# A change to a kernel

A Trainium2 kernel in raw Bass. Each change is traced through the code before it is run; then its result is given, and at the end why.

## The inputs

From the reference program:

~~~python
D_MODEL = 1024
BATCH = 1
SEQ = 256
DEPTH = 2
N_MIXERS = 2
HEAD_DIM = 64
N_HEADS = D_MODEL // HEAD_DIM
ATTN_WIDTH = N_HEADS * HEAD_DIM
ROPE_THETA = 10000.0
NORM_EPS = 1e-6
NSA_KV_HEADS = 2
NSA_GROUP = N_HEADS // NSA_KV_HEADS
NSA_KV_WIDTH = NSA_KV_HEADS * HEAD_DIM
NSA_BRANCHES = 3
CMP_LEN = 32
CMP_STRIDE = 16
CMP_HIDDEN = 256
SLC_LEN = 64
SLC_TOP = 16
WIN_LEN = 512
NSA_IN = ATTN_WIDTH + 6 * NSA_KV_WIDTH + ATTN_WIDTH + NSA_BRANCHES * N_HEADS
SLC_Q_BLOCK = 32
WIN_Q_BLOCK = 128
DIL_PATTERNS = ((128, 1), (512, 4), (2048, 16))
DIL_GROUP_HEADS = (N_HEADS - 2 * (N_HEADS // 3), N_HEADS // 3, N_HEADS // 3)
DIL_IN = 4 * ATTN_WIDTH
DIL_Q_BLOCK = 32
DEPTH_2 = 1
CONV_A_WIDTH = 512
CONV_A_K = 3
DN_HEADS = 8
DN_DK = 128
DN_DV = 128
DN_CONV_K = 5
CHUNK = 64
DN_QK = DN_HEADS * DN_DK
DN_VW = DN_HEADS * DN_DV
N_BRANCH = 2
D_FF = 2816
N_MOD = 9
EPS = 1e-6
IN_COLS = sum(SPLIT_SIZES)
SPLIT_OFFSETS = tuple(int(v) for v in np.cumsum(SPLIT_SIZES)[:-1])
def setup_inputs(seed=0):
    out = dict(first_inputs(seed))
    for name, value in second_inputs(seed + 1).items():
        if name != "x":
            out[name + "_2"] = value
    return out
def setup_inputs(seed=0):
    import zlib
    import numpy as np
    out = dict(_drawn_inputs(seed))
    spreads = {}
    factors = {'norm_g': 3.882,
     'ada_b': 3.415,
     'nsa_pe_k': 8.0,
     'nsa_pe_v': 7.076,
     'nsa_ck_w1': 3.04,
     'nsa_ck_w2': 2.987,
     'norm_ffn1_2': 5.51,
     'norm_mix_2': 2.919,
     'a_log_fwd_2': 2.958,
     'dn_norm_2': 63.535,
     'norm_ffn2_2': 21.918,
     'norm_final_2': 8.697}
    for name, (base, spread) in spreads.items():
        noise = np.random.default_rng([zlib.crc32(name.encode()), seed]).standard_normal(out[name].shape)
        drawn = base * np.exp(spread * noise) if base else spread * noise
        out[name] = jnp.asarray(drawn.astype(out[name].dtype))
    for name, factor in factors.items():
        out[name] = (out[name] * factor).astype(out[name].dtype)
    return out
~~~

## The kernel

This version passes the check below. Parts that the changes do not touch are left out, as marked.

~~~python
# ... lines 1 to 3 stand in the diff
from concourse import mybir
P = 128
T = 256
TT = T // P
D = 1024
KC = D // P
NH, DH = 16, 64
G, HG = 2, 8
SCALE = DH ** -0.5
# ... lines 13 to 26 left out
AX = mybir.AxisListType.X
CHUNKS = 2
UNIT = 512 * CHUNKS
RING = 6
# ... lines 31 to 33 left out
SUMS = 4
FFN_ADAS = {"ffn1": {j: 15 + j for j in range(1, 9)}, "ffn2": {1: 28, 2: 29}}
TOGETHER = {n: range(a, a + 4) for a in (6, 12, 24) for n in range(a, a + 4)}
# ... lines 37 to 39 left out
NORMED = (("dil", 0), ("ffn1_up", 0), ("qkv", 0), ("ffn2_up", 0))
BESIDE = (("nsa", 5), ("dil", 6), ("dil", 7))
Z_OUT = {"nsa": (4, 5), "dil": (6, 7)}
EARLY_Z, EARLY_Z_PAIR = ("nsa", 4), 1
HP = 4
BEHIND = 20
CMP_ADA = (4, 4, 4)
DIL_MASK = ((0, 6, "window"), (6, 11, 4), (11, 16, 16))
N_LEVELS = 6
HALF = P // 2
LINE = 512
def constants():
    p = np.arange(P)
    parts, where, at = [], {}, 0
# ... lines 54 to 80 left out
    row, col = p[:, None] % HALF, np.arange(HALF)[None, :]
# ... lines 82 to 92 left out
    add("four_rows", (p[:, None] % 32) == np.arange(G * NCMP)[None, :])
# ... lines 94 to 100 stand in the diff
        self.count = {"split": 0, "pe": 0, "ada": 0}
        self.outputs = {}
# ... lines 103 to 108 stand in the diff
            first = len(self.units)
            consumer = {"ada": "ada", "pe": "pe", "gemm": "split", "ada_mix": None, "beside": None,
                        "beside_more": None}[kind]
            for i, dmas in enumerate(lots):
# ... lines 113 to 120 stand in the diff
                self.count[consumer] += 1
            units = list(range(first, len(self.units)))
# ... lines 123 to 129 left out
            elif kind in ("beside", "beside_more"):
                for name in dict.fromkeys(key):
# ... lines 132 to 138 stand in the diff
                self.outputs[key] = (len(self.freers), units)
                self.add_output(key, freers, last)
# ... lines 141 to 144 left out
        for stage, j, units in ((*key, units) for key, (_, units) in self.outputs.items()):
# ... lines 146 to 150 left out
        for u, (_, consumer, _) in enumerate(self.units):
# ... lines 152 to 157 left out
        if key in BESIDE:
# ... lines 159 to 166 left out
        last[pair] = len(self.freers) - 1
    def free_count(self, eng, tt, o):
        return sum(eng in f[tt] for f in self.freers[:o + 1])
def column_units(w, width_cols, kc_total, kc=CHUNKS):
    lots = []
    for k0 in range(0, kc_total, kc):
        kn = min(kc, kc_total - k0)
        dmas, at = [], 0
        for ap, c0, cn in w:
            dmas.append((ap[k0 * P:(k0 + kn) * P, c0:c0 + cn].rearrange("(k p) n -> p k n", p=P), kn, width_cols, at, cn))
# ... lines 177 to 183 stand in the diff
Z_AT = 3 * CONV_A + QKV
BA_AT = Z_AT + DN_HEADS * DN_D
GATE_W = 416
def first_stages(A):
    both = {0: ("dve", "act"), 1: ("dve", "act")}
# ... lines 189 to 194 left out
    def ada(n):
        src = (ada0, ada1, a2)[min(n // 6, 2)]
        c = 512 * (n - 6 * min(n // 6, 2))
        return ("ada", ("ada", n), column_units([(src, c, 512)], 512, KC), None)
    def gemm(stage, j, ap, c, n, freers, kc=KC):
        return ("gemm", (stage, j), column_units([(ap, c, n)], n, kc), freers)
    order = (0, 0, 3, 0, 0, 1, 3, 1, 1, 1, 3, 2, 2, 3, 2, 2)
    lots = {n: iter(ada(n)[2]) for n in range(4)}
    s = [("ada_mix", order, [next(lots[n]) for n in order], None)]
    kw_gates = ("gemm", ("nsa", 3), column_units([(w, 1536, 256), (w, 2816, 48)], 304, KC), both)
    def beside(outputs, adas, lead):
        big = [(key, dmas) for key, ap, c in outputs for dmas in column_units([(ap, c, 512)], 512, KC)]
        small = [(("ada", n), dmas) for n in adas for dmas in ada(n)[2]]
        order = []
        for i, unit in enumerate(big):
            order += [unit] + small[lead * i:lead * (i + 1)]
        return ("beside", [key for key, _ in order], [dmas for _, dmas in order], act)
# ... lines 212 to 221 stand in the diff
        (stage, j), *small = keys
        units = column_units([(dw, 512 * j, 512)], 512, KC)
# ... lines 224 to 248 left out
    both = {0: ("dve", "act"), 1: ("dve", "act")}
# ... lines 250 to 282 left out
        self.eng, self.sem, self.n = eng, sem, 0
# ... lines 284 to 291 left out
def build(nc, A, const_ap, out, last_block=2):
    ctx = ExitStack()
    with ctx:
        def sb(name, shape, dtype=F32):
            return ctx.enter_context(nc.sbuf_tensor(name, shape, dtype))
        def sem(name):
            return ctx.enter_context(nc.semaphore(name))
# ... lines 299 to 302 left out
        ident, ones = C("ident"), C("ones")
        c_act = sb("c_act", [P, 2 * KC])
# ... lines 305 to 314 stand in the diff
        lhs_hi = sb("lhs_hi", [P, KC, T], F32R)
        lhs_lo = sb("lhs_lo", [P, KC, T], F32R)
        ring = sb("ring", [P, RING, UNIT])
# ... lines 318 to 334 left out
        bank = [ctx.enter_context(nc.psum_tensor(f"bank{i}", [P, 512], F32))[:, :] for i in range(8)]
# ... lines 336 to 352 left out
        landed = [sem(f"landed{i}") for i in range(RING)]
        pe_units = sem("pe_units")
# ... lines 355 to 359 left out
        ada_units = sem("ada_units")
# ... lines 361 to 370 left out
        const_in = sem("const_in")
# ... lines 372 to 381 stand in the diff
        half_squared, squared = sem("half_squared"), sem("squared")
# ... lines 383 to 394 left out
        plan = Plan(stages)
# ... lines 396 to 409 left out
        stream_end = {"dve": None, "act": None, "pool": None}
        chain = {}
        def await_unit(eng, u):
            eng.wait_ge(landed[u % RING], plan.arrive[u])
        def stream_to(who, last):
            eng = ENG[who]
            if stream_end[who] is not None:
                last = min(last, stream_end[who])
            while streamed[who] <= last:
                u = streamed[who]
                streamed[who] += 1
                dmas, consumer, v = plan.units[u]
                if consumer == "split":
                    n = dmas[0][1] * dmas[0][2]
                    raw, hi, lo = ring[:, u % RING, 0:n], w_hi[:, v % SPLIT, 0:n], w_lo[:, v % SPLIT, 0:n]
                    if who == "act":
                        await_unit(eng, u)
                        if v >= SPLIT:
                            eng.wait_ge(hi_used, v - SPLIT + 1)
                            e, ordinal = plan.rest_of[plan.split_units[v - SPLIT]]
                            eng.wait_ge(lo_ready[e], ordinal + 1)
                        eng.copy(hi, raw).then_inc(hi_ready, 1)
                    elif who == plan.rest_of[u][0]:
                        eng.wait_ge(hi_ready, v + 1)
                        if v >= SPLIT:
                            eng.wait_ge(parts_used, v - SPLIT + 1)
                        eng.tensor_tensor(lo, raw, hi.bitcast(F32), ALU.subtract).then_inc(lo_ready[who], 1)
                elif consumer == "ada" and who == "dve":
                    n = plan.ada_at[u]
                    part = plan.outputs["ada", n][1].index(u)
                    if part == 0 and n >= SUMS:
                        ada_collect_up_to(COLLECTED_BEFORE.get(n, n))
                    for kk in range(CHUNKS * part, CHUNKS * (part + 1)):
                        ada_step(n, kk)
        def stream_ahead(who, stage, j, more=1):
# ... lines 445 to 447 left out
        def gemm(pe, stage, j, left, ready, n, kc_total=KC):
            for _ in gemm_steps(pe, stage, j, left, ready, n, kc_total):
                pass
        def gemm_steps(pe, stage, j, left, ready, n, kc_total=KC, by_tile=0, hi_first=False):
# ... lines 452 to 545 left out
        def await_turns_read(eng, name, banks):
# ... lines 547 to 549 left out
            for e in ("dve", "act"):
                last = [b for b in banks if turn_reader(name, b) == e]
                if last:
                    eng.wait_ge(turn_read[e], turn_count(name, last[-1]))
        def ada_step(n, kk):
# ... lines 555 to 569 stand in the diff
                    dve.wait_ge(ada_units, plan.units[u][2])
                else:
                    link.wait()
                ins = dve.scalar_tensor_tensor(acc, w, s, acc, ALU.mult, ALU.add)
            if k < CHUNKS - 1:
# ... lines 575 to 582 stand in the diff
                assert all(plan.units[v][1] != "ada" and plan.rest_of.get(v, "-")[0] != "dve"
                           for v in range(streamed["dve"], u))
                streamed["dve"] = u + 1
        def sum_columns(n):
            if n in TOGETHER:
                return bank[7][:, 4 * (n % 6):4 * (n % 6) + 4]
            return bank[n] if n < SUMS else bank[7]
        def ada_sum(pe, n):
# ... lines 591 to 597 stand in the diff
                for c in range(4):
# ... lines 599 to 610 stand in the diff
            for i, u in enumerate(plan.outputs["ada", n][1]):
                if not first <= i < last:
                    continue
                await_unit(pe, u)
                for c in range(4):
                    for k in range(CHUNKS):
                        kk = CHUNKS * i + k
                        at = k * 512 + c * P
# ... lines 619 to 644 stand in the diff
                dve.tensor_tensor(mod_shift[:, layer, half], sums, bias, ALU.add).then_inc(mod_ready, 1)
# ... lines 646 to 652 stand in the diff
            else:
                row = gate_row[:, layer % 2, 512 * (part % 2):512 * (part % 2) + 512]
                half_ffn = 0.5 if layer in (2, 4) else 1.0
                dve.tensor_scalar(row, bank[6][:, :], half_ffn, None, ALU.mult).then_inc(mod_ready, 1)
# ... lines 657 to 693 left out
        def norm0_left_act(act):
            for b in range(4):
                act.wait_ge(turn_read["dve"], turn_count("norm0", b))
                left_round(act, left_tmp[:, b % 2, :], lhs_pair(b)[0])
        RESIDUALS = ("nsa_out", "dil_out", "ffn1_down", "mix_out", "ffn2_down")
        A_HALF, B_HALF = slice(0, 512), slice(512, D)
        def stat_at(layer, field, tt, gained=False):
            return stat[:, 6 if gained else layer + 1, field, tt:tt + 1]
        def residual_half_dve(dve, layer):
            stage = RESIDUALS[layer]
            for tt in range(TT):
# ... lines 705 to 711 stand in the diff
# ... lines 712 to 723 left out
        def residual_tile_dve(dve, layer, tt):
# ... lines 725 to 731 stand in the diff
# ... lines 732 to 739 left out
        def square(act, layer, tt, half, gained=False):
# ... lines 741 to 789 left out
        def norm_turn(pe, layer, tt, h):
# ... lines 791 to 799 left out
# ... lines 800 to 806 stand in the diff
# ... lines 807 to 855 left out
        def into_norm(pe, layer, left, ready, kc_total=KC):
# ... lines 857 to 896 left out
        nsa = Space()
# ... lines 898 to 928 left out
        class Attention:
            def __init__(self, name, space, probsT, items):
# ... lines 931 to 944 left out
                self.exp_done = sem(name + "_exp_done")
# ... lines 946 to 949 left out
            def results(self, grp):
                free = bank[0] if grp == self.groups - 1 else bank[4 + grp % 2]
                return free.rearrange("p (t h d) -> p t h d", t=TT, h=HP)
            def pe(self, pe, products, n_products, lead=0):
                n, done = len(self.items), 0
                for p in range(self.steps + 2):
                    for part in range(4):
                        if part == 0 and p < self.steps:
                            self.scores(pe, p)
                        j = 2 * p - 2 + part // 2
                        if part % 2 == 0 and 0 <= j < n:
                            self.turn_probs(pe, j)
                        if part % 2 == 1 and 0 <= j - 2 < n:
                            self.weigh_values(pe, j - 2)
                        behind = 4 * (p - lead) + part + 1
                        while done * 4 * (self.steps - lead) < n_products * behind and done < n_products:
                            next(products)
                            done += 1
            def scores(self, pe, p):
# ... lines 969 to 971 left out
                for i, (q, k, _, _) in enumerate(pair):
                    pe.matmul(bank[i][:, 0:P], q(0), k()[:, 0:P], start=True, stop=True)
                for i, (q, k, _, _) in enumerate(pair):
                    pe.matmul(bank[i][:, P:3 * P], q(1), k(), start=True, stop=True).then_inc(self.scored, 1)
            def turn_probs(self, pe, j):
                pe.wait_ge(self.exp_done, j + 1)
                if j >= 2:
                    pe.wait_ge(self.probsT_ready[j % 2], j // 2)
                for b in range(3):
                    mm = pe.transpose(bank[2 + j % 2][:, b * P:(b + 1) * P],
                                      self.probs[:, j % 2, b * P:(b + 1) * P], ident)
                mm.then_inc(self.probs_turned, 1)
# ... lines 984 to 993 left out
            def dve(self, dve, link, weigh, beside, last_masked, first_half):
                n = len(self.items)
                for p in range(self.steps + 2):
                    if p < self.steps:
                        for i in (2 * p, 2 * p + 1):
                            self.mask(dve, i)
                        dve.wait_ge(self.masked_done, 2 * p + 2)
                        dve.tensor_scalar(self.bias[:, 2 * p:2 * p + 2, :], self.top[:, 2 * p:2 * p + 2, :], -SCALE, None,
                                          ALU.mult).then_inc(self.bias_ready, 1)
                        beside(2 * p)
                        if p == self.steps - 1:
                            last_masked()
                    if 0 <= 2 * p - 1 < n:
                        self.copy_turned(dve, 2 * p - 1)
                    if p == self.steps:
                        first_half()
                    if p < self.steps:
                        beside(2 * p + 1)
                    if p >= 3 and p % 2 == 1:
                        weigh((p - 3) // 2)
# ... lines 1014 to 1037 left out
            def exps(self, act, i):
# ... lines 1039 to 1043 left out
                act.activation(pr[:, P:3 * P], m[:, P:3 * P], ACT.Exp, bias=self.bias[:, i, 1:2],
                               scale=SCALE, accum_out=self.den[:, i, 1:2]).then_inc(self.exp_done, 1)
            def reciprocal(self, dve, g, link):
                dve.wait_ge(self.exp_done, HP * (g + 1))
                link(dve.reciprocal(self.rden[:, g, :, :],
                                    self.den[:, HP * g:HP * (g + 1), :].rearrange("p h t -> p t h")))
        def beside_products(pe, stage, js, ready, pause):
            for i, j in enumerate(js):
# ... lines 1052 to 1057 stand in the diff
            hh = HG * g + h
# ... lines 1059 to 1061 left out
        nsa_att = Attention("nsa_att", Space(0), nsa_probsT, [nsa_item(kT, v, g, h) for g in range(G)
# ... lines 1063 to 1066 left out
        hidden_act, hidden_spread = sem("hidden_act"), sem("hidden_spread")
# ... lines 1068 to 1107 left out
        def nsa_dve(dve, link):
# ... lines 1109 to 1143 left out
            rope_parts(dve, ("nsa", 0), lambda tt: gemm_bank("nsa", 0, tt)[:, :], 8)
# ... lines 1145 to 1158 stand in the diff
            for c in range(2):
                src = hidT[:, 1, c, :].rearrange("p (g n) -> p g n", g=G)
                for g in range(G):
# ... lines 1162 to 1168 stand in the diff
                dve.tensor_copy(k_pair[rows_of, :, odd * NCMP:(odd + 1) * NCMP],
# ... lines 1170 to 1202 left out
            if turn_reader("pc") == "dve":
                n = HG * NCMP
# ... lines 1205 to 1211 stand in the diff
                dve.tensor_tensor(nsa_o[:, tt, HG * g:HG * g + HG, :],
# ... lines 1213 to 1218 stand in the diff
                gt = gates.rearrange("p t (h b) -> p t h b", b=3)[:, :, HG * g + h:HG * g + h + HP, branch]
                link(dve.tensor_tensor(nsa_att.weight[:, grp, :, :], nsa_att.rden[:, grp, :, :], gt, ALU.mult))
                dve.wait_ge(nsa_att.pv_done, HP * (grp + 1))
# ... lines 1222 to 1224 left out
                dve.tensor_tensor(o_part[:, grp % 2, :, :, :], nsa_att.results(grp),
                                  weight.broadcast_to([P, TT, HP, DH]), ALU.mult).then_inc(nsa_att.pv_read, 1)
            out_units = plan.outputs["nsa_out", 0][1]
            def gated(half):
                c = slice(512 * half, 512 * half + 512)
                await_z(dve, "nsa", half)
# ... lines 1231 to 1241 stand in the diff
            dve.wait_ge(nsa_att.pv_read, last + 1)
            link(dve.tensor_tensor(o, o, o_part[:, last % 2, :, :, :], ALU.add))
            turned_left_dve(dve, "nsa_o", range(2))
            stream_to("dve", out_units[0])
            dve.wait_ge(o_added, last)
            gated(1)
# ... lines 1248 to 1253 left out
        def nsa_act(act):
# ... lines 1255 to 1271 left out
            def hidden_parts(kv):
                act.wait_ge(pe_units, plan.units[plan.outputs["cmp", kv][1][-1]][2] + 1)
                act.copy(hid_parts[:, kv, :], bank[6 + kv][:, 0:CMP_HIDDEN]).then_inc(hid_copied, 1)
            def hidden_rows(kv):
                act.wait_ge(hid_turned, kv + 1)
# ... lines 1277 to 1283 stand in the diff
                    act.copy(q_plain[:, tt, 8 * j:8 * j + 8, :], gemm_bank("nsa", j, tt).rearrange(
# ... lines 1285 to 1290 left out
            stream_end["act"] = None
            hidden_parts(1)
# ... lines 1293 to 1299 stand in the diff
            act.activation(p_cmp, s_cmp, ACT.Exp, scale=SCALE).then_inc(cmp_exp, 1)
# ... lines 1301 to 1345 left out
        def nsa_pool(pool):
# ... lines 1347 to 1351 left out
            for grp in range(nsa_att.groups - 1):
# ... lines 1353 to 1355 left out
                pool.wait_ge(nsa_att.pv_read, grp + 1)
# ... lines 1357 to 1360 left out
                pool.tensor_tensor(o, o, o_part[:, grp % 2, :, :, :], ALU.add).then_inc(o_added, 1)
# ... lines 1362 to 1374 stand in the diff
            pe.wait_ge(o_ready, ready + 2)
            turn_tokens(pe, name, src, range(2, 4))
            for n in vectors:
                for _ in range(8):
                    next(steps)
                ada_sum(pe, n)
            for _ in steps:
                pass
        def nsa_pe(pe):
            def project(j, n=512):
                gemm(pe, "nsa", j, from_lhs, "norm0", n)
            def turn_keys(name, src):
                turn(pe, name, 0, [(src[:, tt, g, :, :].rearrange("p a d -> p (a d)"), P, P, g * T + tt * P)
# ... lines 1388 to 1394 stand in the diff
                        at = (2 * CHUNKS * u + k) * G * NCMP
                        mm = pe.matmul(bank[6 + kv][32 * k:32 * k + 32, 0:CMP_HIDDEN], block_rows[:, kv, at:at + 32],
                                       ring[:, unit % RING, k * CMP_HIDDEN:(k + 1) * CMP_HIDDEN], start=(u == 0), stop=(u == 3))
                    mm.then_inc(pe_units, 1)
            def hidden_rows(kv):
                pe.wait_ge(hid_copied, kv + 1)
# ... lines 1401 to 1404 left out
            def some(steps, n):
                for _ in range(n):
                    next(steps)
# ... lines 1408 to 1413 left out
            steps = gemm_steps(pe, "nsa", 0, from_lhs, "norm0", 512)
# ... lines 1415 to 1419 left out
            steps = gemm_steps(pe, "nsa", 1, from_lhs, "norm0", 512)
            some(steps, 12)
            hidden_rows(0)
            pe.wait_ge(rope_done, 2)
# ... lines 1424 to 1435 stand in the diff
# ... lines 1436 to 1438 left out
# ... lines 1439 to 1444 stand in the diff
# ... lines 1445 to 1457 left out
            for tt in range(TT):
                for c in range(KC):
                    at = (tt * KC + c) * 2 * NCMP
# ... lines 1461 to 1472 stand in the diff
                if i >= 2:
                    pe.wait_ge(cmp_pv_read, i - 1)
                pe.matmul(bank[6 + i % 2][:, :], p_cmpT[0:HG * NCMP, tt, g, :],
# ... lines 1476 to 1491 stand in the diff
# ... lines 1492 to 1497 left out
        def dil_mask(h):
            kind = [m for a, b, m in DIL_MASK if a <= h < b][0]
# ... lines 1500 to 1503 left out
        dil_att = Attention("dil_att", Space(0), dil.take(4, 3 * P), [dil_item(h) for h in range(NH)])
        lse_shifted, lse_exp = sem("lse_shifted"), sem("lse_exp")
        def dil_dve(dve, link):
# ... lines 1507 to 1551 left out
            def first_half():
# ... lines 1553 to 1559 stand in the diff
# ... lines 1560 to 1585 left out
        def dil_pe(pe):
# ... lines 1587 to 1598 left out
            pe.wait_ge(mod_ready, 12)
            await_banks(pe, "dil", 4)
            await_banks(pe, "dil", 5)
            products = beside_products(pe, "dil", (6, 7), "norm1", 12)
# ... lines 1603 to 1607 left out
# ... lines 1608 to 1614 stand in the diff
# ... lines 1615 to 1617 left out
        def ffn_dve(dve, name, layer):
            base = 2 * FFN_OUTS * FFN_AT[name]
            for j in range(FFN_OUTS + 1):
                if j < FFN_OUTS:
# ... lines 1622 to 1624 left out
                    for tt in range(TT):
                        dve.wait_ge(silu_done, base + 2 * j + tt + 1)
# ... lines 1627 to 1698 left out
# ... lines 1699 to 1705 stand in the diff
        column_cleared, column_set = sem("column_cleared"), sem("column_set")
# ... lines 1707 to 1713 stand in the diff
# ... lines 1714 to 2242 left out
        def delta_dve(dve, link):
            link.wait()
            dve.wait_ge(z_gained, 2)
            dve.wait_ge(k_len_ready, 3)
# ... lines 2247 to 2253 stand in the diff
                    for dr, name in enumerate(("incl_fwd", "incl_bwd")):
# ... lines 2255 to 2259 left out
                def system(n, a):
                    L, h = lanes[n], head(r, n, a)
                    kk = L.bank[0]
                    dve.wait_ge(d["decay"], at_head(r, n, a))
                    dve.wait_ge(d["products"], at_head(r, n, a))
# ... lines 2265 to 2472 left out
        def _(sp):
            for u, (dmas, consumer, _) in enumerate(plan.units):
                if u == FIRST_UNITS:
                    sp.wait_ge(c_in, 48)
                if u >= RING:
                    _, who, ordinal = plan.units[u - RING]
                    if who == "split":
                        engine, ordinal = plan.rest_of[u - RING]
# ... lines 2481 to 2486 stand in the diff
            for tt in range(TT):
                for e in ("dve", "act"):
                    sp.wait_ge(out_done[e], tt + 1)
                sp.dma_start(out[0, tt * P:(tt + 1) * P, :], result[:, tt, :]).then_inc(stored, 16)
            sp.wait_ge(stored, 16 * TT)
        @block.scalar
        def _(act):
# ... lines 2494 to 2511 left out
            for twice in range(2):
                act.dma_start(w2k[:, :, twice, :], A["nsa_ck_w2"][0].rearrange("(c p) d -> p c d", p=P)).then_inc(w2_in, 16)
            act.dma_start(w2v, A["nsa_cv_w2"][0].rearrange("(c p) d -> p c d", p=P)).then_inc(w2_in, 16)
# ... lines 2515 to 2519 left out
            act.dma_start(first_gain, A["final_g"].partition_broadcast(P)).then_inc(gain_in, 16)
# ... lines 2521 to 2523 left out
# ... lines 2524 to 2529 stand in the diff
        @block.vector
        def _(dve):
# ... lines 2532 to 2536 left out
            dve.wait_ge(cols_done, 1)
# ... lines 2538 to 2608 left out
~~~

## The check

Each version is built for the chip and then run in the instruction-level simulator with its race detector on. The run must end, and the outputs must be finite and agree with the reference within bounds. A version can fail by a data race, a semaphore race, a deadlock, NaN or inf, wrong values, a read of memory that it has not written, or a refusal by the build. The simulator fills memory that was never written with NaN and refuses most reads of bytes that still belong to an earlier tile.

## Change 1, to the kernel above

~~~diff
--- before.py
+++ after.py
@@ -1,3 +1,4 @@
+import itertools
 from contextlib import ExitStack
 import numpy as np
 import concourse.bass as bass
@@ -94,7 +95,17 @@
     return np.ascontiguousarray(np.concatenate(parts, 1)), where
 CONST_TABLE, CONST_AT = constants()
 FIRST_CONST = 2 * P + 2
-ADA_ON_PE = (3,)
+ADA_ON_PE = (3, 8, 9)
+ADA_ORDER = (0, 1, 2, 3, 4, 6, 7, 8, 9, 5, *range(10, 30))
+def ready_count(n):
+    return ADA_ORDER.index(n) + 1
+def summed_count(n):
+    return sum(a not in ADA_ON_PE for a in ADA_ORDER[:ready_count(n)])
+def is_gate(n):
+    return n % 6 >= 4
+def ada_source(A, n):
+    layer = min(n // 6, 2)
+    return layer, 512 * (n - 6 * layer)
 class Plan:
     def __init__(self, stages):
         self.units = []
@@ -103,6 +114,7 @@
         self.freers = []
         self.pair, self.prev, last, self.next_pair = [], [], {}, 1
         self.ada_at = {}
+        self.gate_at = {}
         self.slot_total = [0] * RING
         self.arrive = []
         for kind, key, lots, freers in stages:
@@ -113,8 +125,13 @@
                 if kind == "ada_mix":
                     consumer = "pe" if key[i] in ADA_ON_PE else "ada"
                 elif kind in ("beside", "beside_more"):
-                    consumer = "ada" if key[i][0] == "ada" else "split"
+                    consumer = "split" if key[i][0] != "ada" else "pe" if key[i][1] in ADA_ON_PE else "ada"
                 slot = len(self.units) % RING
+                if consumer == "ada":
+                    n = key[i][1] if kind in ("beside", "beside_more") else key[i] if kind == "ada_mix" else key[1]
+                    if is_gate(n) and n not in self.gate_at.values():
+                        self.gate_at[len(self.units)] = n
+                        self.slot_total[slot] += 16
                 self.slot_total[slot] += 16 * len(dmas)
                 self.arrive.append(self.slot_total[slot])
                 self.units.append((dmas, consumer, self.count[consumer]))
@@ -132,7 +149,7 @@
                     mine = [u for u, m in zip(units, key) if m == name]
                     self.outputs[name] = (None if name[0] == "ada" else len(self.freers), mine)
                     if name[0] == "ada":
-                        self.ada_at.update((u, name[1]) for u in mine)
+                        self.ada_at.update((u, name[1]) for u in mine if name[1] not in ADA_ON_PE)
                     else:
                         self.add_output(name, freers if kind == "beside" else freers[name], last)
             elif kind == "gemm":
@@ -177,7 +194,7 @@
             at += cn
         lots.append(dmas)
     return lots
-ARENA = 21392
+ARENA = 21264
 UP_AT = 2048
 LAST_BLOCK = 2
 QKV = 3 * DN_HEADS * DN_D
@@ -212,10 +229,17 @@
     first_cmp, second_cmp = [("pe", ("cmp", i), column_units([(c, 0, 256)], 256, 16, 2 * CHUNKS), None)
                              for i, c in enumerate((ck, cv))]
     s += [gemm("nsa", 2, w, 1024, 512, both), ada(4), kw_gates]
-    s += [gemm("nsa", 0, w, 0, 512, both), ada(5), first_cmp]
+    s += [gemm("nsa", 0, w, 0, 512, both), first_cmp]
     s += [gemm("nsa", 1, w, 512, 512, both), second_cmp]
     s += [gemm("nsa", 4, w, 1792, 512, act), ada(6), ada(7)]
-    s.append(beside([(("nsa", 5), w, 2304)], range(8, 10), 2))
+    big = column_units([(w, 2304, 512)], 512, KC)
+    lots = {n: iter(ada(n)[2]) for n in (5, 8, 9)}
+    small = (8, 8, 8, 8, 5, 9, 9, 5, 5, 9, 9, 5)
+    order, units = [], []
+    for i, unit in enumerate(big):
+        order += [("nsa", 5)] + [("ada", n) for n in small[3 * i:3 * i + 3]]
+        units += [unit] + [next(lots[n]) for n in small[3 * i:3 * i + 3]]
+    s.append(("beside", order, units, act))
     s += [gemm("nsa_out", j, o, 512 * j, 512, gated) for j in range(2)]
     lots = {n: iter(ada(n)[2]) for n in range(10, 14)}
     def mixed(keys, freers):
@@ -305,10 +329,12 @@
         small_ident = sb("small_ident", [2 * KC, 2 * KC])
         mod_shift = sb("mod_shift", [P, 5, KC])
         mod_tmp = sb("mod_tmp", [P, 4])
+        direct_sum = sb("direct_sum", [P, 2, 4])
         mod_scale = sb("mod_scale", [P, 5, KC])
         stat = sb("stat", [P, 7, 3, TT])
         one_column = sb("one_column", [P, 31])
-        rows = sb("rows", [P, 3, P])
+        rows = sb("rows", [P, 4, P])
+        gate_bias = rows.rearrange("p r c -> p (r c)")
         cols = sb("cols", [P, 3, P])
         sb("to_line", [P, -(-nc.sbuf_base // LINE) * LINE // 4 - nc.sbuf_base // 4])
         assert nc.sbuf_base % LINE == 0
@@ -372,10 +398,11 @@
         cols_done = sem("cols_done")
         cols_ready = sem("cols_ready")
         c_ready = sem("c_ready")
+        bias_cleared = sem("bias_cleared")
         ada_summed = sem("ada_summed")
         mod_ready = sem("mod_ready")
+        direct_read = sem("direct_read")
         dve_chain = sem("dve_chain")
-        act_chain = sem("act_chain")
         x_half, x_full = sem("x_half"), sem("x_full")
         x_scaled = sem("x_scaled")
         gained_half, gained_full = sem("gained_half"), sem("gained_full")
@@ -555,15 +582,19 @@
             dve, link = nc.vector, chain["dve"]
             u = plan.outputs["ada", n][1][kk // CHUNKS]
             acc = ada_acc[:, n % SUMS, :]
-            if n >= SUMS and kk == 0 and n - SUMS not in ADA_ON_PE:
-                dve.wait_ge(ada_summed, n - SUMS + 1 - sum(a < n - SUMS for a in ADA_ON_PE))
+            if kk == 0:
+                earlier = [a for a in range(n % SUMS, n, SUMS) if a not in ADA_ON_PE]
+                if earlier:
+                    dve.wait_ge(ada_summed, summed_count(earlier[-1]))
             k = kk % CHUNKS
             if k == 0:
                 await_unit(dve, u)
             w = ring[:, u % RING, k * 512:(k + 1) * 512]
             c = (0 if n < 12 else KC) + kk
             s = c_act[:, c:c + 1]
-            if kk == 0:
+            if kk == 0 and is_gate(n):
+                ins = dve.scalar_tensor_tensor(acc, w, s, gate_bias, ALU.mult, ALU.add)
+            elif kk == 0:
                 ins = dve.tensor_scalar(acc, w, s, None, ALU.mult)
             else:
                 if k == 0:
@@ -575,8 +606,7 @@
                 link.mark(ins)
             else:
                 ins.then_inc(ada_units, 1)
-        def ada_beside(n0, i):
-            n, kk = n0 + i // 8, i % 8
+        def ada_beside(n, kk):
             ada_step(n, kk)
             if kk % CHUNKS == CHUNKS - 1:
                 u = plan.outputs["ada", n][1][kk // CHUNKS]
@@ -591,7 +621,8 @@
             _, units = plan.outputs["ada", n]
             pe.wait_ge(ada_units, plan.units[units[-1]][2] + 1)
             if n >= SUMS:
-                pe.wait_ge(mod_ready, TOGETHER[n][0] if n in TOGETHER else n)
+                first = TOGETHER[n][0] if n in TOGETHER else n
+                pe.wait_ge(mod_ready, ready_count(4) if n == 5 else ready_count(first) - 1)
             acc = ada_acc[:, n % SUMS, :]
             sums = sum_columns(n)
             if n % 6 < 4:
@@ -599,12 +630,7 @@
                     mm = pe.matmul(sums[:, c:c + 1], acc[:, c * P:(c + 1) * P], ones[:, 0:1],
                                    start=True, stop=True)
             else:
-                for c in range(4):
-                    r = 4 * n + c
-                    mm = pe.matmul(bank[6][:, c * P:(c + 1) * P], ones, acc[:, c * P:(c + 1) * P],
-                                   start=True, stop=False)
-                    mm = pe.matmul(bank[6][:, c * P:(c + 1) * P], bias_pick(r), rows[0:120, 2, :],
-                                   start=False, stop=True)
+                mm = pe.matmul(bank[6][:, :], ones, acc, start=True, stop=True)
             mm.then_inc(ada_summed, 1)
         def ada_direct(pe, n, first, last):
             acc = bank[n][:, 0:16]
@@ -619,26 +645,46 @@
                         mm = pe.matmul(acc[:, 4 * i + c:4 * i + c + 1], ring[:, u % RING, at:at + P],
                                        c_act[:, kk:kk + 1], start=(k == 0), stop=(k == CHUNKS - 1))
                 mm.then_inc(pe_units, 1)
-        def bias_pick(r):
-            return ident[0:120, r:r + 1].broadcast_to([120, P])
+        def direct_columns(n):
+            return bank[n - 6][:, 3 * P:3 * P + 16]
+        def ada_direct_steps(pe, n):
+            for i, u in enumerate(plan.outputs["ada", n][1]):
+                await_unit(pe, u)
+                for c in range(4):
+                    for k in range(CHUNKS):
+                        kk = CHUNKS * i + k
+                        at = k * 512 + c * P
+                        mm = pe.matmul(direct_columns(n)[:, 4 * i + c:4 * i + c + 1], ring[:, u % RING, at:at + P],
+                                       c_act[:, kk:kk + 1], start=(k == 0), stop=(k == CHUNKS - 1))
+                    if c == 3:
+                        mm.then_inc(pe_units, 1)
+                    yield
+        def ada_direct_read(dve):
+            dve.wait_ge(pe_units, plan.units[plan.outputs["ada", 9][1][-1]][2] + 1)
+            for n in (8, 9):
+                dve.tensor_reduce(direct_sum[:, n - 8, :], direct_columns(n).rearrange("p (i c) -> p c i", c=4),
+                                  AX, ALU.add).then_inc(direct_read, 1)
         collected = [0]
         def ada_collect_up_to(n):
             while collected[0] < n:
-                ada_collect(collected[0])
+                ada_collect(ADA_ORDER[collected[0]])
         def ada_collect(n):
             dve, link = nc.vector, chain["dve"]
-            assert collected[0] == n, n
+            assert ADA_ORDER[collected[0]] == n, n
             collected[0] += 1
             layer, part = n // 6, n % 6
             sums = sum_columns(n)[:, 0:4]
-            if n in ADA_ON_PE:
+            if n in (8, 9):
+                dve.wait_ge(direct_read, 2)
+                sums = direct_sum[:, n - 8, :]
+            elif n in ADA_ON_PE:
                 dve.wait_ge(pe_units, plan.units[plan.outputs["ada", n][1][-1]][2] + 1)
                 dve.wait_ge(mod_ready, n)
                 link(dve.tensor_reduce(mod_tmp[:, :], bank[n][:, 0:16].rearrange("p (i c) -> p c i", c=4), AX, ALU.add))
                 sums = mod_tmp[:, :]
             else:
                 last = TOGETHER[n][-1] if n in TOGETHER else n
-                dve.wait_ge(ada_summed, last + 1 - sum(a < last for a in ADA_ON_PE))
+                dve.wait_ge(ada_summed, summed_count(last))
             half = slice(4 * (part % 2), 4 * (part % 2) + 4)
             bias = cols[:, 2, 4 * n:4 * n + 4]
             if part < 2:
@@ -646,7 +692,7 @@
             elif part < 4:
                 gain = cols[:, 0, 16 + 8 * layer + half.start:16 + 8 * layer + half.stop]
                 if n in TOGETHER:
-                    dve.wait_ge(mod_ready, n)
+                    dve.wait_ge(mod_ready, ready_count(n) - 1)
                 link(dve.tensor_tensor(mod_tmp[:, :], sums, bias, ALU.add))
                 dve.scalar_tensor_tensor(mod_scale[:, layer, half], mod_tmp[:, :], 1.0, gain,
                                          ALU.add, ALU.mult).then_inc(mod_ready, 1)
@@ -705,7 +751,7 @@
                 await_output(dve, stage, 0, tt)
                 if layer:
                     dve.wait_ge(x_full, 2 * layer - 1 + tt)
-                dve.wait_ge(mod_ready, 6 * layer + 5)
+                dve.wait_ge(mod_ready, ready_count(6 * layer + 4))
                 dve.tensor_tensor(y_gated[:, tt, :], gemm_bank(stage, 0, tt)[:, :], gate_row[:, layer % 2, A_HALF],
                                   ALU.mult).then_inc(y_ready[tt], 1)
         def residual_half_pool(pool, layer):
@@ -725,7 +771,7 @@
             stage = RESIDUALS[layer]
             await_tile(dve, stage, 1, tt)
             dve.wait_ge(x_half, 2 * layer + tt + 1)
-            dve.wait_ge(mod_ready, 6 * layer + 6)
+            dve.wait_ge(mod_ready, ready_count(6 * layer + 5))
             if layer == 2:
                 dve.wait_ge(x_scaled, tt + 1)
             dve.tensor_tensor(y_gated[:, tt, :], gemm_bank(stage, 1, tt)[:, :], gate_row[:, layer % 2, B_HALF],
@@ -800,7 +846,7 @@
             mm.then_inc(turned, 1)
         def shift_left_act(act, layer, tt, h):
             name, b = f"norm{layer + 1}", 2 * tt + h
-            act.wait_ge(mod_ready, 6 * layer + 10)
+            act.wait_ge(mod_ready, ready_count(6 * layer + 9))
             await_turn(act, name, b)
             if b >= 2:
                 act.wait_ge(left_lo, LEFT_AT[name, b - 2] + 1)
@@ -1052,6 +1098,16 @@
                 for _ in range(pause if i else 0):
                     yield
                 yield from gemm_steps(pe, stage, j, from_lhs, ready, 512)
+        def with_direct(products, n_products, vectors, n_direct):
+            direct, done = itertools.chain(*vectors), 0
+            for i in range(n_products):
+                next(products)
+                yield
+                while done * n_products < n_direct * (i + 1):
+                    next(direct)
+                    done += 1
+                    yield
+            yield from products
         def head_rows(h):
             return slice(DH * (h % 2), DH * (h % 2) + DH)
         def nsa_item(kT, v, g, h):
@@ -1145,14 +1201,13 @@
             stream_to("dve", plan.outputs["nsa", 1][1][2])
             read_turns("dve", "ks", lambda b: ksT.rearrange("p g t -> p (g t)"), [0])
             stream_to("dve", plan.outputs["nsa", 1][1][3])
-            ada_collect_up_to(6)
-            stream_end["dve"] = plan.outputs["nsa", 1][1][-1]
+            stream_end["dve"] = plan.outputs["nsa", 4][1][1]
             rope_parts(dve, ("nsa", 1), lambda tt: gemm_bank("nsa", 1, tt)[:, :], 8)
             stream_end["dve"] = None
             ada_done = [0]
             def some_ada(n):
                 for _ in range(n):
-                    ada_beside(6, ada_done[0])
+                    ada_beside((6, 7, 5)[ada_done[0] // 8], ada_done[0] % 8)
                     ada_done[0] += 1
             read_turns("dve", "qp", lambda b: qpT[:, 2 * b:2 * b + 2, :].rearrange("p c t -> p (c t)"), range(2))
             dve.wait_ge(hidden_act, 2)
@@ -1162,7 +1217,6 @@
                     ins = dve.tensor_copy(hid_rep[:, c, g, :, :], src[:, g:g + 1, :].broadcast_to([P, HG, NCMP]))
             ins.then_inc(hidden_spread, 1)
             read_turns("dve", "qp", lambda b: qpT[:, 2 * b:2 * b + 2, :].rearrange("p c t -> p (c t)"), range(2, 4))
-            stream_to("dve", plan.outputs["nsa", 4][1][1])
             dve.wait_ge(cmp_kv_done, 1)
             for odd in range(2):
                 rows_of = slice(DH * odd, DH * odd + DH)
@@ -1205,7 +1259,6 @@
                 await_turn(dve, "pc")
                 dve.tensor_copy(p_cmpT.rearrange("p t g q -> p (t g q)")[0:n, :],
                                 turn_bank("pc")[0:n, :]).then_inc(turn_read["dve"], 1)
-            some_ada(CMP_ADA[2])
             for i in range(4):
                 tt, g = i // 2, i % 2
                 dve.wait_ge(cmp_pv_done, i + 1)
@@ -1213,6 +1266,7 @@
                                   bank[6 + i % 2].rearrange("p (h d) -> p h d", d=DH),
                                   w_cmp[:, tt, HG * g:HG * g + HG].rearrange("p (h o) -> p h o", o=1).broadcast_to([P, HG, DH]),
                                   ALU.mult).then_inc(cmp_pv_read, 1)
+            some_ada(CMP_ADA[2])
             def weigh(grp):
                 g, branch, h = grp // 4, 1 + grp // 2 % 2, HP * (grp % 2)
                 nsa_att.reciprocal(dve, grp, link)
@@ -1231,11 +1285,12 @@
                 o = nsa_o.rearrange("p t h d -> p t (h d)")[:, :, c]
                 dve.tensor_tensor(o, o, z_act[:, :, c], ALU.mult).then_inc(o_ready, 1)
             def first_half():
+                ada_direct_read(dve)
                 dve.wait_ge(o_added, 4)
                 gated(0)
             n_before = ada_done[0]
             def ada_in_attention(i):
-                some_ada(n_before + (32 - n_before) * (i + 1) // 32 - ada_done[0])
+                some_ada(n_before + (24 - n_before) * (i + 1) // 32 - ada_done[0])
             nsa_att.dve(dve, link, weigh, ada_in_attention, lambda: None, first_half)
             last = nsa_att.groups - 1
             o = nsa_o[:, :, NH - HP:NH, :]
@@ -1277,7 +1332,7 @@
                 act.activation(hidT[:, kv, :, :].rearrange("p c n -> p (c n)"),
                                bank[6 + kv][:, HID_AT:HID_AT + 2 * G * NCMP], ACT.Silu).then_inc(hidden_act, 1)
             for j in range(2):
-                stream_end["act"] = plan.outputs["nsa", 1][1][-1]
+                stream_end["act"] = (plan.outputs["nsa", 1][1][-1], plan.outputs["nsa", 4][1][1])[j]
                 for tt in range(TT):
                     await_output(act, "nsa", j, tt)
                     await_rotation(act, j, tt)
@@ -1293,7 +1348,6 @@
             read_turns("act", "qp", lambda b: qpT[:, 2 * b:2 * b + 2, :].rearrange("p c t -> p (c t)"), range(2))
             hidden_rows(1)
             read_turns("act", "qp", lambda b: qpT[:, 2 * b:2 * b + 2, :].rearrange("p c t -> p (c t)"), range(2, 4))
-            stream_to("act", plan.outputs["nsa", 4][1][1])
             read_turns("act", "qr", lambda b: qrT[:, 2 * b:2 * b + 2, :].rearrange("p c t -> p (c t)"), range(4))
             stream_to("act", plan.outputs["nsa", 4][1][3])
             act.wait_ge(cmp_shifted, 1)
@@ -1362,13 +1416,14 @@
             stream_to("pool", units[-1])
             residual_half_pool(pool, 0)
             rstd_pool(pool, 0)
-        def by_halves(pe, stage, name, ready, src, products, vectors):
+        def by_halves(pe, stage, name, ready, src, products, vectors, columns_read=0):
             for _ in range(8):
                 next(products)
             pe.wait_ge(o_ready, ready + 1)
             turn_tokens(pe, name, src, range(2))
             for _ in products:
                 pass
+            pe.wait_ge(direct_read, columns_read) if columns_read else None
             steps = gemm_steps(pe, stage, 0, from_lhs, name, 512)
             for _ in range(16):
                 next(steps)
@@ -1388,7 +1443,7 @@
                                    for g in range(G) for tt in range(TT)])
             def hidden_parts(kv):
                 pe.wait_ge(blocks_ready, kv + 1)
-                pe.wait_ge(mod_ready, 5 + kv)
+                pe.wait_ge(mod_ready, ready_count(4))
                 for u, unit in enumerate(plan.outputs["cmp", kv][1]):
                     await_unit(pe, unit)
                     for k in range(2 * CHUNKS):
@@ -1424,12 +1479,11 @@
             turn_keys("ks", ks2)
             pe.wait_ge(rope_done, 4)
             turn_keys("kw", kw2)
-            some(steps, 24)
-            pe.wait_ge(hidden_act, 1)
-            ada_sum(pe, 5)
             for _ in steps:
                 pass
             hidden_parts(1)
+            steps = gemm_steps(pe, "nsa", 4, from_lhs, "norm0", 512)
+            some(steps, 12)
             n = G * NCMP
             o1 = plan.outputs["nsa", 1][0]
             for tt in range(TT):
@@ -1439,6 +1493,7 @@
             turn_tokens(pe, "qp", plain_rows, range(2))
             hidden_rows(1)
             turn_tokens(pe, "qp", plain_rows, range(2, 4))
+            some(steps, 12)
             pe.wait_ge(hidden_act, 2)
             pe.wait_ge(w2_in, 48)
             for c in range(2):
@@ -1461,12 +1516,11 @@
                     mm = pe.matmul(bank[6][:, at:at + 2 * NCMP], qpT[:, c, tt * P:(tt + 1) * P], k_pair[:, c // 4, :],
                                    start=True, stop=True)
             mm.then_inc(cmp_scored, 1)
-            steps = gemm_steps(pe, "nsa", 4, from_lhs, "norm0", 512)
-            some(steps, 24)
+            some(steps, 12)
             pe.wait_ge(cmp_exp, 1)
             turn(pe, "pc", 0, [(p_cmp[:, tt, HG * g:HG * g + HG, :].rearrange("p h n -> p (h n)"), P, HG * NCMP,
                                 (2 * tt + g) * P) for tt in range(TT) for g in range(G)])
-            some(steps, 8)
+            some(steps, 4)
             await_turns_read(pe, "pc", [0])
             for i in range(4):
                 tt, g = i // 2, i % 2
@@ -1476,16 +1530,17 @@
                           v_blocks[0:HG * NCMP, g, :, :].rearrange("p h d -> p (h d)"),
                           start=True, stop=True).then_inc(cmp_pv_done, 1)
                 if i % 2:
-                    some(steps, 8)
+                    some(steps, 4)
             await_turns_read(pe, "qr", range(4))
             await_banks(pe, "nsa", 0)
             await_banks(pe, "nsa", 1)
             await_banks(pe, "nsa", 4)
             pe.wait_ge(cmp_pv_read, 4)
-            products = beside_products(pe, "nsa", (5,), "norm0", 0)
-            nsa_att.pe(pe, products, 48 - BEHIND, lead=1)
+            products = with_direct(beside_products(pe, "nsa", (5,), "norm0", 0), 48 - BEHIND,
+                                   [ada_direct_steps(pe, n) for n in (8, 9)], 32)
+            nsa_att.pe(pe, products, 48 - BEHIND + 32, lead=1)
             by_halves(pe, "nsa_out", "nsa_o", 0, lambda tt, c: nsa_o[:, tt, 2 * c:2 * c + 2, :].rearrange("p h d -> p (h d)"),
-                      products, range(6, 10))
+                      products, (6, 7, 5), 2)
             into_norm(pe, 0, from_lhs, "nsa_o")
         dil = Space(nsa_rope_end)
         dil_q, dil_k, dil_v = [dil.take(TT, NH, DH) for _ in range(3)]
@@ -1553,7 +1608,7 @@
                 group_weights()
                 dve.wait_ge(dil_att.pv_read, 2)
                 gated(0)
-            dil_att.dve(dve, link, weigh, lambda i: ada_beside(14, i), shift_tops, first_half)
+            dil_att.dve(dve, link, weigh, lambda i: ada_beside(14 + i // 8, i % 8), shift_tops, first_half)
             dve.wait_ge(dil_att.pv_read, dil_att.groups)
             turned_left_dve(dve, "dil_o", range(2))
             stream_to("dve", out_units[0])
@@ -1608,7 +1663,7 @@
         result = Space(UP_AT + 2 * FC * T).take(TT, D)
         first_gain, last_gain = dil_z[:, 0, :], gate_row[:, 1, :]
         GAINS = {1: (first_gain, 1, gained), 4: (last_gain, 2, result)}
-        silu_done, h_ready = sem("silu_done"), sem("h_ready")
+        silu_done = sem("silu_done")
         ffn = Space(0)
         up_a, up_h = ffn.take(2, TT, 256), ffn.take(2, TT, 256)
         assert ffn.at <= UP_AT and UP_AT + 2 * FC * T <= ARENA
@@ -1699,7 +1754,7 @@
         y_b = qkT[:, 0:DN_HEADS, :].rearrange("p h (t d) -> p t h d", t=TT)
         pads_ready = sem("pads_ready")
         rows_in = sem("rows_in")
-        rate_ready, z_ready, z_gained = sem("rate_ready"), sem("z_ready"), sem("z_gained")
+        rate_ready, z_gained = sem("rate_ready"), sem("z_gained")
         conv_done, qkv_ready = sem("conv_done"), sem("qkv_ready")
         sq_ready, qk_summed_pair, qk_sum_read = sem("sq_ready"), sem("qk_summed_pair"), sem("qk_sum_read")
         qk_rows_read, qk_turned = sem("qk_rows_read"), sem("qk_turned")
@@ -1707,7 +1762,7 @@
         k_len_ready = sem("k_len_ready")
         sp_ready, sp_exp, sp_sum, sp_ln = sem("sp_ready"), sem("sp_exp"), sem("sp_sum"), sem("sp_ln")
         g_ready, g_summed, g_cum_ready = sem("g_ready"), sem("g_summed"), sem("g_cum_ready")
-        a_merged, b_gated, merged_ready = sem("a_merged"), sem("b_gated"), sem("merged_ready")
+        merged_ready = sem("merged_ready")
         def padded_out(b):
             return padded[:, b % 2, :, 2:T + 2]
         def tap_weight(b, tap, h):
@@ -2247,7 +2302,7 @@
             for r in range(ROUNDS):
                 def ada_steps(s):
                     for step in range(sum(LEVEL_STEPS[r][:s]), sum(LEVEL_STEPS[r][:s + 1])):
-                        ada_beside(26 + r, step)
+                        ada_beside(26 + r + step // 8, step % 8)
                 for n, a in ORDER:
                     L = lanes[n]
                     dve.wait_ge(d["rows"], at_head(r, n, a))
@@ -2481,6 +2536,16 @@
                         sp.wait_ge(lo_ready[engine], ordinal + 1)
                     else:
                         sp.wait_ge({"pe": pe_units, "ada": ada_units}[who], ordinal + 1)
+                if u in plan.gate_at:
+                    n = plan.gate_at[u]
+                    layer, c = ada_source(A, n)
+                    earlier = [v for v in plan.gate_at if v < u]
+                    if earlier:
+                        sp.wait_ge(ada_units, plan.units[earlier[-1]][2] + 1)
+                    else:
+                        sp.wait_ge(bias_cleared, 1)
+                    row = (A["ada_b"][0], A["ada_b"][1], A["b_ada_2"][0])[layer].rearrange("(o c) -> o c", o=1)
+                    sp.dma_start(gate_bias[0:1, :], row[:, c:c + 512]).then_inc(landed[u % RING], 16)
                 for src, kn, width, at, cn in dmas:
                     dst = ring[:, u % RING, 0:kn * width].rearrange("p (k n) -> p k n", k=kn)[:, :, at:at + cn]
                     sp.dma_start(dst, src).then_inc(landed[u % RING], 16)
@@ -2524,6 +2589,8 @@
         def _(pool):
             pool.wait_ge(first_const_in, 16)
             norm0_pool(pool)
+            pool.wait_ge(cols_done, 1)
+            pool.memset(gate_bias, 0.0).then_inc(bias_cleared, 1)
             nsa_pool(pool)
             dil_pool(pool)
             second_pool(pool)
~~~

### Trace

1. Hunks in order.
- `ADA_ON_PE` becomes (3, 8, 9). New `ADA_ORDER`, `ready_count`, `summed_count`, `is_gate`, `ada_source`.
- `Plan`: `gate_at`, 16 more on `slot_total` at each gate vector's first unit; PE vectors leave `ada_at`.
- `ARENA` shrinks by 128; ada(5) moves into a block with 8, 9 and ("nsa", 5).
- New `direct_sum`; `rows` grows to [P, 4, P], aliased as `gate_bias`.
- Semaphores `bias_cleared`, `direct_read` added; `act_chain`, `h_ready`, `z_ready`, `a_merged`, `b_gated` removed.
- `ada_step` reads `gate_bias`; `ada_beside(n, kk)`; `ada_sum` gate path is one matmul into bank 6.
- `ada_direct_steps` writes banks 2, 3, columns 384:400; `ada_direct_read` reads them.
- `mod_ready` waits use `ready_count`; `stream_end` moves; gemm ("nsa", 4) starts earlier; `some_ada` reordered; `by_halves` vectors (6, 7, 5).
- SP DMAs a bias row into `gate_bias[0:1]`; Pool memsets `gate_bias`.

2. Counts. `ready_count`: 4→5, 6→6, 7→7, 8→8, 9→9, 5→10, n≥10→n+1. Residual waits: layer 0 gives 5 and 10, layer 1 gives 11 and 12 as before. `shift_left_act` layer 0 waits 9, which covers vectors 6 to 9. `ada_summed` order on PE is 0, 1, 2, 4, then 6, 7, 5; `summed_count` gives 4→4, 6→5, 7→6, 5→7, 10→8. These agree. For n = 6 and 7, `last` is 9 and `summed_count(9)` is 6, so 6 and 7 are both summed.

3. Accumulator slots (`n % 4`). n=5 uses slot 1 after 1; n=6 slot 2 waits `summed_count(2)`=3; n=7 slot 3 has earlier [3] filtered, no wait. n=12: earlier 0, 4, 8 gives 4. n=13: 1, 5, 9 gives 5, wait 7. n=11 waits on 7, value 6. Each slot is guarded by its last DVE user.

4. `gate_bias` writers and readers. Pool waits `cols_done` ≥1, then memsets and increments `bias_cleared`. SP waits on it before the first bias DMA (n=4). DVE reads at kk=0 after `await_unit`, whose `arrive` includes the extra 16, so both DMAs and the memset precede the read. The next bias DMA waits `ada_units` ≥ ordinal+1 of the previous gate's first unit; that increment rides on kk=1, which follows kk=0 through `link.wait()`. Write after read is closed. Value: only partition 0 holds the bias, the rest is 0, and the ones matmul sums partitions, so the bias is added once. Does the memset destroy `rows` early? Its old second reader `rows[0:120, 2, :]` is removed; the transposes behind `cols_done` are left out.

5. Can SP's gate wait deadlock? In the delta phase n=28 then n=29: SP at 29's first unit needs DVE to finish 28's first unit, already loaded. In the dil block, if 11's first unit follows 10's first, the same holds. 16 and 17, 22 and 23 likewise. `earlier[-1]` is the previous gate in unit order because the dict is filled in order. No cycle from printed lines.

6. Unit order in the new block: B0 8 8 8 | B1 8 5 9 | B2 9 5 5 | B3 9 9 5. PE takes 28 products and 32 direct steps, with done·28 < 32(i+1): 2 after product 0, 3 after product 1, 32 after product 27. Each unit is 4 steps, so 8a..8d fill steps 0 to 15, 9a..9d steps 16 to 31. The total 60 matches `48 - BEHIND + 32`. A big unit costs about 12 products, so B0 is in use for products 0 to 11, B1 for 12 to 23, B2 from 24. Unit 9c sits at position 13 and needs position 7 (5a) consumed; 9d at 14 needs B2's low part, made by a split engine, not by PE consumption beyond the `SPLIT` depth. PE asks for 9d at step 28, near product 24. B2's split needs B0 used if SPLIT is 2, true after product 12. 9c is asked near product 21, about 45 of 60 yields, attention step 12 or so.

7. When does DVE consume 5a? Before attention, the removed `stream_to` is replaced by `stream_end`; `n_before` is 12 if all three `CMP_ADA` calls run. The remaining 12 steps spread as 12+12(i+1)//32: steps 12 to 15 finish vector 7; steps 16, 17 (5a) come at (i+1)=14 and 16, so 5a is done at i=15, p=7. PE at p=12 already has it. Earlier: ring positions 2 to 5 wait on 7's units. 7c is done at step 13, i+1=6; 7d at step 15, i+1=11, p=5. With ring 6, 8a (position 1) needs 6d... the unit six back: sequence 6a-d, 7a-d, B0, so B0 needs 6c, 8a 6d, 8b 7a, 8c 7b, B1 7c, 8d 7d. PE needs 8d at step 12, yield about 23 of 60, p about 6 or 7 with lead 1 (done·60 < 60·behind, 4 yields per p): yield 23 is p≈6.7. DVE's `beside(10)` at p=5 needs from PE nothing later than the scores of p=5. It is met. 8c at yield about 15, p≈4.7, needs 7b, finished before attention. 9a (position 7) needs 8a; 9b needs 8b. No cycle.

8. `ada_beside` asserts that units skipped by DVE are not "ada" and have no DVE split. For 5a the skipped ones are B0, 8s, B1: `rest_of` is built in left-out lines from BESIDE units. 5c follows 5b directly; 5d skips B3, 9c, 9d.

9. PSUM banks 2 and 3. `direct_columns(8)` is bank 2, `(9)` bank 3, the same banks `turn_probs` writes (0:384) and `copy_turned` reads. The Trainium skill (PSUM — Partial Sum Buffer) states that a PE write and another engine's read in one bank and quadrant collide even at disjoint columns. Trip p=1: part 0 runs `turn_probs(0)` into bank 2, increments `probs_turned`, then behind=1 runs product 0. Part 1: behind=2 runs direct step 0, two matmuls into bank 2 columns 384, with only `await_unit` before it. The copy of bank 2 starts once `probs_turned` rises. Does PE wait for that copy first? At part 1, j=0, `j - 2` is negative, so `weigh_values` is skipped; no wait. Part 2 `turn_probs(1)` has j<2, no `probsT_ready` wait. So the copy of bank 2 for j=0 and direct steps 0 and 1 are unordered. The body of `copy_turned` and the even-j reader are left out, but the matmul carries no wait on that copy, and `probs_turned` rises for j=0 before the matmul is issued. The same recurs for vector 9: DVE `copy_turned(2p-1)` reads bank 3 while direct steps write it.

10. Remaining. The `start=True` of each column pair only clears bits; both k matmuls are issued together, so sums hold. `ada_direct_read` at p=steps reads bank 2 on DVE while the last transposes (j=30, 31 at p=16) and the other engine's copy may touch it, a second unordered bank pair. SBUF: `rows` +512 B offsets ARENA −512 B; `direct_sum` adds 32 B.

11. Weighing. Counts, values and the ring order close. The direct matmuls into banks 2 and 3 run with no semaphore against the readers of those banks, on every schedule, first at p=1. Byte ranges are disjoint, so the fault rests on the bank rule. The forecast is a PSUM bank conflict reported as a data race.

Verdict before the run: it fails with a data race (chance of passing: 33 in 100).

### Result

The version failed with a data race.

~~~text
PsumBankConflict: PSUM bank conflict (core 0): Activation READ(bank2) and the earlier PE WRITE(bank2) both use PSUM bank 2, partitions 0-31, and nothing orders them: the earlier instruction is PE instruction #438 and engine Activation is only synchronized with PE instructions through #430.
Prior Instruction I-7189 :  PE Matmult out=[dt.float32@bank2_set+385:[[512, 128], [1, 1]]] in=[dt.float32@c_act_set+1:[[16, 128], [1, 1]], dt.float32@ring_set+3712:[[6144, 128], [1, 128]]] start_tensor_calc=False stop_tensor_calc=True tile_size=(128, 128) tile_position=(0, 0) 
Current Instruction I-1181 : ACT TensorCopy wait:S[nsa_att_probs_turned]>=1 out=[dt.float32@arena_set+11872:[[21264, 128], [1, 384]]] in=[dt.float32@bank2_set:[[512, 128], [1, 384]]]  update:S[nsa_att_probsT_act]++1
~~~

## Trying a fix

Step 9 found this: PE Matmult I-7189 writes bank2 column 385 while ACT copy I-1181, waiting only for nsa_att_probs_turned>=1, reads bank2. Direct steps belong after the probsT_ready wait, before that bank's transposes. Step 10's DVE read also needs a wait for ACT's last copy.

~~~diff
--- before.py
+++ after.py
@@ -997,5 +997,5 @@
                 free = bank[0] if grp == self.groups - 1 else bank[4 + grp % 2]
                 return free.rearrange("p (t h d) -> p t h d", t=TT, h=HP)
-            def pe(self, pe, products, n_products, lead=0):
+            def pe(self, pe, products, n_products, lead=0, direct=None):
                 n, done = len(self.items), 0
                 for p in range(self.steps + 2):
@@ -1005,5 +1005,5 @@
                         j = 2 * p - 2 + part // 2
                         if part % 2 == 0 and 0 <= j < n:
-                            self.turn_probs(pe, j)
+                            self.turn_probs(pe, j, direct)
                         if part % 2 == 1 and 0 <= j - 2 < n:
                             self.weigh_values(pe, j - 2)
@@ -1020,8 +1020,11 @@
                 for i, (q, k, _, _) in enumerate(pair):
                     pe.matmul(bank[i][:, P:3 * P], q(1), k(), start=True, stop=True).then_inc(self.scored, 1)
-            def turn_probs(self, pe, j):
+            def turn_probs(self, pe, j, direct=None):
                 pe.wait_ge(self.exp_done, j + 1)
                 if j >= 2:
                     pe.wait_ge(self.probsT_ready[j % 2], j // 2)
+                if direct is not None and j % 2 == (j >= len(self.items) // 2):
+                    next(direct)
+                    next(direct)
                 for b in range(3):
                     mm = pe.transpose(bank[2 + j % 2][:, b * P:(b + 1) * P],
@@ -1099,14 +1102,4 @@
                     yield
                 yield from gemm_steps(pe, stage, j, from_lhs, ready, 512)
-        def with_direct(products, n_products, vectors, n_direct):
-            direct, done = itertools.chain(*vectors), 0
-            for i in range(n_products):
-                next(products)
-                yield
-                while done * n_products < n_direct * (i + 1):
-                    next(direct)
-                    done += 1
-                    yield
-            yield from products
         def head_rows(h):
             return slice(DH * (h % 2), DH * (h % 2) + DH)
@@ -1286,4 +1279,5 @@
                 dve.tensor_tensor(o, o, z_act[:, :, c], ALU.mult).then_inc(o_ready, 1)
             def first_half():
+                dve.wait_ge(nsa_att.probsT_ready[0], len(nsa_att.items) // 2)
                 ada_direct_read(dve)
                 dve.wait_ge(o_added, 4)
@@ -1537,7 +1531,7 @@
             await_banks(pe, "nsa", 4)
             pe.wait_ge(cmp_pv_read, 4)
-            products = with_direct(beside_products(pe, "nsa", (5,), "norm0", 0), 48 - BEHIND,
-                                   [ada_direct_steps(pe, n) for n in (8, 9)], 32)
-            nsa_att.pe(pe, products, 48 - BEHIND + 32, lead=1)
+            products = beside_products(pe, "nsa", (5,), "norm0", 0)
+            nsa_att.pe(pe, products, 48 - BEHIND, lead=1,
+                       direct=itertools.chain(ada_direct_steps(pe, 8), ada_direct_steps(pe, 9)))
             by_halves(pe, "nsa_out", "nsa_o", 0, lambda tt, c: nsa_o[:, tt, 2 * c:2 * c + 2, :].rearrange("p h d -> p (h d)"),
                       products, (6, 7, 5), 2)
~~~

Vector 8 takes two steps in each even turn 0 to 14, vector 9 in each odd turn 17 to 31: 32 steps, in unit order. Each write follows the bank's previous copy, and the next copy waits for later transposes. PE gains no wait on a copy. The ring handover stays near its old timing. Left-out ACT streaming, and faults behind the first one in the moved hunks, are the main risks. Chance of passing: 66 in 100.

The patched version passed the check.

The run confirms that tying the direct steps to `turn_probs` clears the reported conflict; the patched version was not run on a chip. The patch cures the fault. It gives up the even spread of direct steps between products: sixteen of the 32 turns now carry two each. The added DVE wait takes `probsT_ready[0]` for ACT's count, read from the index in `turn_probs`, and no run tested it alone.

## Why change 1 failed

The rule comes from the Trainium skill (PSUM — Partial Sum Buffer): two engines in one bank and quadrant need an order even at disjoint columns, and two reads collide as well. Before the change, the `probs_turned`/`probsT_ready` handshake protected the transposes and copies. The Trainium skill (TensorE: Matmul & The Clock Gate) states that matmuls complete in program order, so the later transposes' increment covers the direct steps issued before them.

On a chip, an overlap raises `PSUM_COLLISION` and can corrupt the copy.

The trace in hindsight. Step 9 decided it, naming bank 2, j=0 and direct steps 0 and 1. The message settles its open points: ACT is the even-j reader, waiting only on `probs_turned`, and the checker enforces the bank rule at disjoint columns.

Two ring counts are false. Step 6: "needs position 7 (5a)"; 5a is position 6, position 7 is 9a, and B3 at 12 waits on 5a. Step 7: "9b needs 8b"; 9b is position 9, six back is 8c. Step 7 also puts 8c at "yield about 15"; direct step 8 follows product 7, so it is yield 17, at p=5. Step 5 places n=28 and n=29 in the delta phase, but the printed `FFN_ADAS` assigns them to "ffn2".

Steps 4, 5 and 8 rested on left-out lines, step 6 on a guessed `SPLIT`, step 7 on an assumed `n_before` of 12, step 10 on the unprinted `copy_turned`. Step 10's second pair appears in no message; the patched version orders it, but no run showed it failing. Step 10 also names the last transposes, but DVE calls `copy_turned(31)` before `first_half()`. If that unprinted copy waits for its own transposes, those of j=30 are complete too, and only ACT's copy is left open.

To carry over. When new matmuls borrow spare columns of a PSUM bank that another engine already reads, check that each one is ordered against every access by another engine to the same bank and quadrant. One way is to issue it after the wait for the previous read and no later than the instruction whose increment releases the next read. Disjoint columns give no protection.
